# A change to a kernel

A Trainium2 kernel in raw Bass. Each change is traced through the code before it is run; then its result is given, and at the end why.

## The inputs

From the reference program:

~~~python
D_MODEL = 1024
BATCH = 1
SEQ = 256
DEPTH = 2
N_MIXERS = 2
N_A_LAYERS = (DEPTH + 1) // 2
N_B_LAYERS = DEPTH // 2
CHUNK = 128
GATE_WIDTH = D_MODEL
GATE_GROUPS = 8
GATE_GROUP_DIM = GATE_WIDTH // GATE_GROUPS
WINDOW_DILATIONS = ((128, 1), (512, 4), (2048, 16))
N_DIL_GROUPS = len(WINDOW_DILATIONS)
ATT_HEADS = 8
HEAD_DIM = 64
ATT_WIDTH = ATT_HEADS * HEAD_DIM
N_BUCKETS = 32
MAX_EXACT = N_BUCKETS // 2
REL_MAX_DISTANCE = max(w for w, _ in WINDOW_DILATIONS)
D_FF = 4 * D_MODEL
EPS = 1e-6
NEG_INF = -1e30
CHUNK_2 = 64
POOL_WINDOWS = (2, 4, 8, 16)
N_POOL_GROUPS = len(POOL_WINDOWS)
POOL_GROUP_DIM = D_MODEL // N_POOL_GROUPS
CONV_WIDTH = 3
D_FF_2 = ((8 * D_MODEL // 3 + 255) // 256) * 256
N_SUB = 3
N_MOD = 3
RMS_EPS = 1e-6
N_POOL_LAYERS = (DEPTH + 1) // 2
N_CONV_LAYERS = DEPTH // 2
_drawn_inputs = setup_inputs
def setup_inputs(seed=0):
    out = dict(first_inputs(seed))
    for name, value in second_inputs(seed + 1).items():
        if name != "x":
            out[name + "_2"] = value
    return out
def setup_inputs(seed=0):
    import zlib
    import numpy as np
    out = dict(_drawn_inputs(seed))
    spreads = {}
    factors = {'a_ln_b': 4.474}
    for name, (base, spread) in spreads.items():
        noise = np.random.default_rng([zlib.crc32(name.encode()), seed]).standard_normal(out[name].shape)
        drawn = base * np.exp(spread * noise) if base else spread * noise
        out[name] = __import__('jax').numpy.asarray(drawn.astype(out[name].dtype))
    for name, factor in factors.items():
        out[name] = (out[name] * factor).astype(out[name].dtype)
    return out
~~~

## The kernel

This version passes the check below. Parts that the changes do not touch are left out, as marked.

~~~python
from contextlib import ExitStack
import math
import numpy as np
import concourse.bass as bass
from concourse import mybir
ALU = mybir.AluOpType
ACT = mybir.ActivationFunctionType
AX_X = mybir.AxisListType.X
F32 = mybir.dt.float32
F32R = mybir.dt.float32r
P = 128
D = 1024
KT = D // P
TOKENS = 256
TT = TOKENS // P
SLAB = 2048
UPK = 4
UPN = SLAB // UPK
DOWNK = SLAB // D
RING = 3
FILL = 4
# ... lines 22 to 32 left out
NG = len(WINDOWS)
N_BUCKETS = 32
VLEN = 3 * P
NEG_INF = -1e30
GROUPS = 8
# ... lines 38 to 44 stand in the diff
    ROWS[_name] = (sum(n for _, n in ROWS.values()), _n)
N_ROWS = sum(n for _, n in ROWS.values())
MLP_BODIES = (MLP_CHUNKS - 2) // MLP_BODY
ADA_AT = {"mlp0": 0, "qkv": MLP_CHUNKS, "mlp1": MLP_CHUNKS + 2, "ffn0": ADA_UNITS, "ffn1": ADA_UNITS + FFN_CHUNKS - 2}
MODS = {"mlp1": (0,), "ffn0": (1, 2), "ffn1": (3,), "ffn2": (4, 5)}
MOD_FILLS = 2 * KT // FILL
GATES = {"ffn0": (0, 1), "ffn1": (2,), "ffn2": (3, 4), "ffn3": (5,)}
GATE_HALF = {sub: n for subs in GATES.values() for n, sub in enumerate(subs)}
FFN_AT = {"ffn0": 0, "ffn1": 1, "ffn2": 2, "ffn3": 3}
def tr_of(u):
    return 3 * (u // 2) + u % 2
def bucket_masks():
    m = np.zeros((N_BUCKETS + 1, NG, VLEN), np.float32)
    exact = N_BUCKETS // 2
    longest = max(w for w, _ in WINDOWS)
    for g, (window, dil) in enumerate(WINDOWS):
        for i in range(VLEN):
            d = TOKENS - 1 - i
            if d < 0 or d % dil or d // dil > window // dil:
                m[N_BUCKETS, g, i] = NEG_INF
                continue
            b = d if d < exact else min(
# ... lines 67 to 72 stand in the diff
def mid_fill(p, name, c):
    return p.tr + NORM_FILLS + TT * c + (MOD_FILLS * len(MODS.get(name, ())) if c else 0)
def plan():
    def fused(name, slabs, chunks):
        fills = NORM_FILLS + TT * chunks + MOD_FILLS * len(MODS.get(name, ()))
        return name, slabs * chunks, chunks, fills, TT * chunks, 1
    parts = [
# ... lines 80 to 83 left out
        fused("mlp0", 4, MLP_CHUNKS),
        ("qkv", 18, 9, NORM_FILLS + 6 * TT, 0, 1),
        ("attn", 0, 0, 3 * HEADS, 0, 0),
        ("attn_out", 2, 0, TT, TT, 0),
# ... lines 88 to 94 stand in the diff
        ("conv_out", 4, 0, 2 * KT, 0, 0),
        fused("ffn3", 3, FFN_CHUNKS),
        ("final2", 0, 0, 0, 0, 1),
    ]
    at, c = {}, [0, 0, 0, 0, 0]
    for name, *n in parts:
        at[name] = Phase(*c)
        c = [a + b for a, b in zip(c, n)]
    at["end"] = Phase(*c)
    return at
# ... lines 105 to 111 stand in the diff
    with ctx:
        def sb(name, shape, dt=F32):
            return ctx.enter_context(nc.sbuf_tensor(name, shape, dt))
        def sem(name):
            return ctx.enter_context(nc.semaphore(name))
        raw = sb("raw", [P, RING, SLAB])
        w_hi = sb("w_hi", [P, RING, SLAB], F32R)
        w_lo = sb("w_lo", [P, RING, SLAB], F32R)
        ada_raw = sb("ada_raw", [P, 2, SLAB])
        ada_acc = sb("ada_acc", [P, ADA_COLS])
        res = sb("res", [P, TT, D])
        xn = sb("xn", [P, TT, D])
        xT_hi = sb("xT_hi", [P, KT, TOKENS], F32R)
        xT_lo = sb("xT_lo", [P, KT, TOKENS], F32R)
# ... lines 126 to 131 left out
        ones = sb("ones", [P, P])
# ... lines 133 to 140 left out
        mod = sb("mod", [P, 3, 2 * KT])
        gain = sb("gain", [P, 3, KT])
# ... lines 143 to 148 left out
        region = sb("region", [P, 10752])
        g_u = region[:, 0:2048].rearrange("p (t n) -> p t n", t=TT)
        g_v = region[:, 2048:4096].rearrange("p (t n) -> p t n", t=TT)
        ln_g = region[:, 4096:5120]
        ln_b = region[:, 5120:6144]
        ws_raw = region[:, 6144:7168].rearrange("p (g n) -> p g n", g=GROUPS)
        ws_T = region[:, 7168:8192].rearrange("p (g n) -> p g n", g=GROUPS)
        rows = region[0:N_ROWS, 8192:8320]
        rows_b = region[0:72, 8320:8576].rearrange("p (l n) -> p l n", l=2)
        rel = region[0:N_BUCKETS + 1, 8576:8600]
        mask_sb = region[0:N_BUCKETS + 1, 8600:8600 + NG * VLEN].rearrange("p (g n) -> p g n", g=NG)
        bias_v = region[0:HEADS, 8600:8600 + NG * VLEN]
        qkT = region[:, 0:6144].rearrange("p (f n) -> p f n", f=24)
        v_tok = region[:, 6144:9216].rearrange("p (t n) -> p t n", t=TT)
# ... lines 163 to 176 stand in the diff
        tr_ps = ctx.enter_context(nc.psum_tensor("tr_ps", [P, 2, 512], F32))
        raw_landed = [sem(f"raw_landed{i}") for i in range(RING)]
        ada_landed = [sem(f"ada_landed{i}") for i in range(2)]
        x_landed, small_landed = sem("x_landed"), sem("small_landed")
        ln_landed, mask_landed = sem("ln_landed"), sem("mask_landed")
        bias_stored = sem("bias_stored")
        bias_landed = [sem(f"bias_landed{i}") for i in range(2)]
        row_landed, gF_landed, ps_landed = sem("row_landed"), sem("gF_landed"), sem("ps_landed")
        ws_landed, o_ready = sem("ws_landed"), sem("o_ready")
        out_stored = sem("out_stored")
        hi_ready, lo_ready, slab_used = sem("hi_ready"), sem("lo_ready"), sem("slab_used")
        ada_step = sem("ada_step")
        consts_ready, ws_masked = sem("consts_ready"), sem("ws_masked")
        up0_ready, acc0_ready = sem("up0_ready"), sem("acc0_ready")
        tr_ready, tr_hi, tr_read = sem("tr_ready"), sem("tr_hi"), sem("tr_read")
        xT_ready = sem("xT_ready")
        res_ready, sumsq_ready, rstd_ready = ([sem(f"{n}{t}") for t in range(TT)]
                                              for n in ("res_ready", "sumsq_ready", "rstd_ready"))
        xn_ready = sem("xn_ready")
        msq_ready = sem("msq_ready")
        gelu_done, relu_done, mlp_mid = sem("gelu_done"), sem("relu_done"), sem("mlp_mid")
        var_ready, ln_rstd, vn_ready, mix_ready, gated = (sem("var_ready"), sem("ln_rstd"), sem("vn_ready"),
                                                          sem("mix_ready"), sem("gated"))
        cond_ready = sem("cond_ready")
        bias_ps_ready, bias_sb_ready = sem("bias_ps_ready"), sem("bias_sb_ready")
        qkv_copied = sem("qkv_copied")
        score_ready, logit_ready, max_ready, prob_ready = (sem("score_ready"), sem("logit_ready"), sem("max_ready"),
                                                           sem("prob_ready"))
        pv_ready = sem("pv_ready")
# ... lines 206 to 212 stand in the diff
        dve_step = sem("dve_step")
        block = ctx.enter_context(nc.Block())
        NORM = {n: at[n].norm for n in ("gate_in", "mlp0", "qkv", "mlp1", "final1", "ffn0", "pool", "ffn1", "ffn2",
                                        "conv_in", "ffn3", "final2")}
        XN = {n: i for i, n in enumerate(n for n in NORM if n != "final1")}
        XT = {n: i for i, n in enumerate(n for n in XN if n not in ("pool", "final2"))}
        SUBS = ["ffn0", "pool", "ffn1", "ffn2", "conv_in", "ffn3"]
# ... lines 220 to 224 left out
        def load_bias(eng, h):
            skew = bass.AP(tensor=bias_rows.tensor, offset=h * NG * VLEN, ap=[[1, P], [VLEN, NG], [1, TOKENS]])
            eng.dma_start(bias_t[:, h % 2], skew).then_inc(bias_landed[h % 2], 16)
        @block.sync
        def _(sp):
            sp.dma_start(res[:, :, :], x.rearrange("b (t p) n -> p (b t) n", p=P)).then_inc(x_landed, 16)
# ... lines 231 to 236 left out
            for name, (r0, n) in ROWS.items():
                sp.dma_start(rows[r0:r0 + n, :], srcs[name]).then_inc(small_landed, 16)
            sp.dma_start(rows_b, ada_b_2.rearrange("l (k p) -> k l p", p=P)).then_inc(small_landed, 16)
            sp.dma_start(ws_raw, a_w_s[0].rearrange("g t s -> t g s")).then_inc(ws_landed, 16)
            def load(g, src, view):
                n = g if isinstance(g, int) else None
                slot = (g if n is not None else g[0]) % RING
                if n is not None:
                    if n >= RING:
                        sp.wait_ge(hi_ready, n - RING + 1)
                        sp.wait_ge(lo_ready, n - RING + 1)
                else:
                    sp.wait_ge(hi_ready, g[1] + (g[0] - RING + 1))
                    sp.wait_ge(lo_ready, g[1] + (g[0] - RING + 1))
                dst = view(raw[:, slot, :])
                for h in range(2):
# ... lines 253 to 257 left out
                    sp.dma_start(dst[part], src[part]).then_inc(raw_landed[slot], 16)
# ... lines 259 to 264 left out
            for n, chunk in enumerate((2, 3, 0, 1)):
# ... lines 266 to 268 left out
                if n == 1:
                    sp.dma_start(ln_g, a_ln_g.to_broadcast([P, D])).then_inc(ln_landed, 16)
                    sp.dma_start(ln_b, a_ln_b.to_broadcast([P, D])).then_inc(ln_landed, 16)
                    sp.dma_start(rel[0:N_BUCKETS, :], rel_bias).then_inc(mask_landed, 16)
                    sp.dma_start(mask_sb, masks).then_inc(mask_landed, 16)
# ... lines 274 to 293 left out
            sp.wait_ge(bias_sb_ready, 1)
            sp.dma_start(bias_rows.rearrange("(h n) -> h n", h=HEADS), bias_v).then_inc(bias_stored, 16)
# ... lines 296 to 301 left out
            sp.wait_ge(bias_stored, 16)
            g = at["attn_out"].slab
            load(g, down_src(b_w_out[0], 0), down_view)
            sp.wait_ge(xn_ready, 2 * XN["qkv"] + 2)
# ... lines 306 to 309 left out
            sp.wait_ge(xn_ready, 2 * XN["mlp1"] + 2)
            sp.dma_start(gF, final_norm_g.rearrange("(a n) -> a n", a=1).to_broadcast([P, D])).then_inc(gF_landed, 16)
            def gate_rows(layer):
                if layer:
                    sp.wait_ge(res_ready[1], NORM["ffn2"])
                for s in range(3):
                    sp.dma_start(gate_B[:, s, :], ada_b_2[layer:layer + 1, (3 * s + 2) * D:(3 * s + 3) * D]
                                 .to_broadcast([P, D])).then_inc(row_landed, 16)
            def ffn(name, idx, rows_of=None):
                g0 = at[name].slab
                layer, which = divmod(idx, 2)
                w_in, w_out = ffn_w_in_2[layer, which], ffn_w_out_2[layer, which]
                for j in range(2):
                    for s in range(2):
                        load(g0 + 2 * j + s, ffn_src(w_in, s, j * HALF), ffn_view)
                if rows_of is not None:
                    gate_rows(rows_of)
                load(g0 + 4, down_src(w_out, 0), down_view)
                with sp.Fori(0, FFN_CHUNKS - 2) as i:
                    for s in range(2):
# ... lines 330 to 335 stand in the diff
                 lambda r: r.rearrange("p (k n) -> p k n", k=KT))
            ffn("ffn1", 1)
            ffn("ffn2", 2, 1)
            g = at["conv_in"].slab
# ... lines 340 to 346 left out
            ffn("ffn3", 3)
            sp.dma_start(gF, final_g_2.rearrange("(a n) -> a n", a=1).to_broadcast([P, D])).then_inc(gF_landed, 16)
            for t in range(TT):
                sp.wait_ge(xn_ready, 2 * XN["final2"] + t + 1)
                sp.dma_start(out[0, t * P:(t + 1) * P, :], xn[:, t, :]).then_inc(out_stored, 16)
            sp.wait_ge(out_stored, 16 * TT)
        @block.gpsimd
        def _(pool):
# ... lines 355 to 366 stand in the diff
                                    base=1 - P, pattern=[[1, P]], channel_multiplier=1).then_inc(consts_ready, 1)
            pool.wait_ge(ws_landed, 16)
            nc.gpsimd.affine_select(out=ws_raw, in_=ws_raw, compare_op=ALU.is_ge, fill=0.0, base=0,
                                    pattern=[[0, GROUPS], [-1, P]], channel_multiplier=1).then_inc(ws_masked, 1)
            def inverse_root(src, dst, ready):
                nc.gpsimd.tensor_tensor(dst, src, neg_half[:, 0:1], ALU.pow).then_inc(ready, 1)
            scaled = [0]
            def root_of(src, scale, t, ready):
                nc.gpsimd.tensor_scalar(msq[:, t:t + 1], src, scale, EPS, ALU.mult, ALU.add).then_inc(msq_ready, 1)
# ... lines 376 to 392 left out
        def _(act):
            def split_hi(slot, n):
# ... lines 395 to 404 left out
                nc.scalar.activation(w_hi[:, slot, :], raw[:, slot, :], ACT.Copy).then_inc(hi_ready, 1)
            def ahead(g, i=None, per=0):
                n = g + RING
                split_hi(n % RING, n if i is None else (n, i, per))
            def plus(i, k, per=1):
                return k if i is None else i * per + k
            def hi_part(dst, tr, i=None, per=0):
                act.wait_ge(tr_ready, plus(i, tr + 1, per))
                src = tr_ps[:, tr % 2, 0:dst.shape[1] * P].rearrange("p (f n) -> p f n", n=P)
                nc.scalar.activation(dst, src, ACT.Copy).then_inc(tr_hi, 1)
# ... lines 415 to 421 left out
            def norm_out(name, t, gain_of):
                for b in range(KT // FILL):
                    fill = at[name].tr + (KT // FILL) * t + b
                    act.wait_ge(tr_ready, fill + 1)
                    for q in range(FILL):
                        k = b * FILL + q
                        scale, bias = gain_of(k)
                        dst, src = xn[:, t, k * P:(k + 1) * P], tr_ps[:, fill % 2, q * P:(q + 1) * P]
# ... lines 430 to 433 left out
                    a.then_inc(tr_read, 1)
            def enter(name, gain_of, before=(), after=(), sub=None):
# ... lines 436 to 440 left out
                if sub is not None:
                    act.wait_ge(mod_ready, sub + 1)
# ... lines 443 to 462 left out
            c0 = ROWS["c"][0]
# ... lines 464 to 469 left out
            for c in range(4):
                ahead(g)
                dst = (g_v, g_u)[c // 2]
# ... lines 473 to 487 left out
            def mlp(name):
                p = at[name]
                m0 = 0 if name == "mlp0" else MLP_CHUNKS
                unit0 = ADA_AT[name]
# ... lines 492 to 566 left out
            def copy_probs(u):
                for a in range(1 + u % 2):
                    tr = p.tr + tr_of(u) + a
                    act.wait_ge(tr_ready, tr + 1)
                    if a == 0 and u >= 2:
                        act.wait_ge(pv_ready, u - 1)
                    nc.scalar.activation((mid, pre)[u % 2][:, :, :].rearrange("p t n -> p (t n)")[:, a * 384:(a + 1) * 384],
                                         tr_ps[:, tr % 2, 0:384], ACT.Copy).then_inc(tr_read, 1)
# ... lines 575 to 584 left out
            def affine(sub):
                s = sub % 3
                return lambda k: (gain[:, s, k:k + 1], mod[:, s, k:k + 1])
            def ffn(name):
                p = at[name]
                unit0 = ADA_AT.get(name)
                def gates(c, t, g, i=None):
                    if t == 0:
                        act.wait_ge(up0_ready, plus(i, p.up + c + 1))
                    else:
                        act.wait_ge(slab_used, plus(i, g + 2, 3))
                    nc.scalar.activation(pre[:, t, 0:HALF], up_ps[:, t, 0:HALF], ACT.Silu).then_inc(silu_done, 1)
                def transposed(c, i=None, f0=0):
                    for t in range(TT):
                        hi_part(hT_hi[:, f0:f0 + 2, t * P:(t + 1) * P], mid_fill(p, name, c) + t, i, 2)
                def begin(c, g, i=None):
                    unit = None if unit0 is None or c < 2 else unit0 + c - 2
                    if unit is not None:
                        load_ada(unit, 0, i, 1)
                    ahead(g, i, 3)
                    if unit is not None:
                        load_ada(unit, 1, i, 1)
                    for t in range(TT):
                        gates(c, t, g, i)
                    ahead(g + 1, i, 3)
                def step(c, g, i=None):
                    begin(c, g, i)
                    transposed(c, i)
                    ahead(g + 2, i, 3)
                g = p.slab
                gates(0, 0, g)
                ahead(g)
                gates(0, 1, g)
                ahead(g + 1)
                transposed(0)
                step(1, g + 2)
                with act.Fori(0, FFN_CHUNKS - 3) as i:
                    step(2, g + 5, i)
                begin(FFN_CHUNKS - 1, g + 3 * FFN_CHUNKS - 4)
                transposed(FFN_CHUNKS - 1, f0=2)
# ... lines 625 to 634 stand in the diff
            ffn("ffn2")
            enter("conv_in", affine(4), [last("conv_in") - 1], [last("conv_in")], 4)
            p = at["conv_in"]
            g = p.slab
            for c in range(6):
                ahead(g)
                if c // 2 != 1:
                    dst = xn if c < 2 else b_tok
# ... lines 643 to 651 left out
                if c == 4:
                    for k in range(KT):
                        act.wait_ge(tr_ready, at["conv_out"].tr + k + 1)
                        nc.scalar.activation(uT[:, k, CONV_W - 1:], tr_ps[:, (at["conv_out"].tr + k) % 2, 0:TOKENS],
                                             ACT.Copy).then_inc(tr_read, 1)
            for k in range(0, KT, 2):
                act.wait_ge(tr_read, at["conv_out"].tr + KT + k + 2)
                nc.scalar.activation(xT_hi[:, k:k + 2, :], conv[:, k:k + 2, :], ACT.Copy).then_inc(conv_hi, 1)
# ... lines 660 to 665 left out
        def _(dve):
            steps = [0]
            def own(ins):
                ins.then_inc(dve_step, 1)
                steps[0] += 1
                dve.wait_ge(dve_step, steps[0])
            def plus(i, k, per=1):
                return k if i is None else i * per + k
            def split_lo(slot, n):
# ... lines 675 to 684 left out
                nc.vector.tensor_tensor(w_lo[:, slot, :], raw[:, slot, :], w_hi[:, slot, :].bitcast(F32),
                                        ALU.subtract).then_inc(lo_ready, 1)
            def ahead(g, i=None, per=0):
                n = g + RING
                split_lo(n % RING, n if i is None else (n, i, per))
            def lo_part(hi, lo, tr, h, i=None, per=0):
                dve.wait_ge(tr_hi, plus(i, h + 1, per))
                src = tr_ps[:, tr % 2, 0:lo.shape[1] * P].rearrange("p (f n) -> p f n", n=P)
                nc.vector.tensor_tensor(lo, src, hi.bitcast(F32), ALU.subtract).then_inc(tr_read, 1)
# ... lines 694 to 697 left out
            def norm_split(name, t):
                for b in range(KT // FILL):
                    dve.wait_ge(tr_read, at[name].tr + (KT // FILL) * t + b + 1)
# ... lines 701 to 704 left out
                    nc.vector.tensor_tensor(lo, src, hi.bitcast(F32), ALU.subtract).then_inc(xT_ready, 1)
# ... lines 706 to 722 left out
            def ada(u, s, i=None, per=0):
                col = plus(i, (u % ADA_UNITS) * UPN, per * UPN)
                dst = ada_acc[:, bass.ds(col, UPN)]
                dve.wait_ge(ada_landed[s], plus(i, 16 * (u + 1), 16 * per))
                for q in range(UPK):
                    k = s * UPK + q
                    src = ada_raw[:, s, q * UPN:(q + 1) * UPN]
                    if k == 0:
                        a = nc.vector.tensor_scalar(dst, src, cond[:, k:k + 1], None, ALU.mult)
                    else:
                        dve.wait_ge(ada_step, plus(i, 8 * u + k, 8 * per))
                        a = nc.vector.scalar_tensor_tensor(out=dst, in0=src, scalar=cond[:, k:k + 1], in1=dst,
                                                           op0=ALU.mult, op1=ALU.add)
                    a.then_inc(ada_step, 1)
            def modulation(name, sub):
                layer, s = divmod(sub, 3)
                fill = mid_fill(at[name], name, 0) + TT + MOD_FILLS * MODS[name].index(sub)
# ... lines 740 to 752 left out
            def residual(g, product, gate=None, sub=None):
                def products(t):
# ... lines 755 to 765 left out
                    nc.vector.tensor_tensor(res[:, t, :], res[:, t, :], src, ALU.add).then_inc(res_ready[t], 1)
                return products
            last = lambda name: at[name].slab - 1
            for n, dst in ((0, vecT[:, :]), (1, adabT[:, 0, :]), (2, adabT[:, 1, :])):
                dve.wait_ge(tr_ready, n + 1)
                nc.vector.tensor_copy(dst, tr_ps[:, n % 2, 0:dst.shape[1]]).then_inc(tr_read, 1)
            dve.wait_ge(tr_read, 3)
# ... lines 773 to 779 left out
            for c in range(4):
                ahead(g)
                if c == 1:
                    p = at["positions"]
                    for q in range(GROUPS):
                        dve.wait_ge(tr_ready, p.tr + q + 1)
                        nc.vector.tensor_copy(ws_T[:, q, :], tr_ps[:, (p.tr + q) % 2, 0:P]).then_inc(tr_read, 1)
# ... lines 787 to 800 left out
                if c == 2:
                    dve.wait_ge(ln_landed, 32)
                    for t in range(TT):
# ... lines 804 to 807 left out
                        nc.vector.tensor_tensor(g_v[:, t, :], g_v[:, t, :], ln_b, ALU.add).then_inc(vn_ready, 1)
# ... lines 809 to 820 left out
            for n in range(NORM_FILLS):
                t, b = divmod(n, KT // FILL)
                tiles = (slice(None), slice(b * FILL, (b + 1) * FILL), slice(t * P, (t + 1) * P))
                lo_part(xT_hi[tiles], xT_lo[tiles], p.tr + n, p.split + n)
# ... lines 825 to 827 left out
            def mlp(name):
                p = at[name]
                unit0 = ADA_AT[name]
                h0 = p.split
                def transposed(c, i=None, cper=0):
                    for t in range(TT):
                        tiles = (slice(None), slice(None), slice(t * P, (t + 1) * P))
# ... lines 835 to 844 stand in the diff
                            for sub in MODS.get(name, ()):
                                modulation(name, sub)
                        ahead(g + s, i, 4 * per)
                        ada(unit0 + c, s, i, per)
# ... lines 849 to 860 left out
            with dve.Fori(0, 2) as i:
                for b in range(3):
                    g = p.slab + 2 * b
                    ahead(g, i, 6)
                    for c in ((), (0,), (1, 2))[b]:
                        for t in range(TT):
                            tr = tr0 + TT * c + t
                            dve.wait_ge(tr_ready, i * (3 * TT) + (tr + 1))
                            nc.vector.tensor_copy(qkT[:, bass.ds(i * 12 + 4 * c, 4), t * P:(t + 1) * P],
                                                  tr_ps[:, tr % 2, :].rearrange("p (f n) -> p f n", n=P))\
                                .then_inc(tr_read, 1)
# ... lines 872 to 879 left out
            def logits(u):
# ... lines 881 to 885 left out
                if u >= 2:
                    dve.wait_ge(tr_ready, at["attn"].tr + tr_of(u - 1))
                dst = xn[:, t, 0:NG * nk].rearrange("p (g n) -> p g n", g=NG)
                nc.vector.scalar_tensor_tensor(
                    out=dst, in0=acc[:, t, 0:NG * TOKENS].rearrange("p (g n) -> p g n", g=NG)[:, :, 0:nk],
                    scalar=HD ** -0.5, in1=bias_t[:, h % 2, :, TOKENS - nk:TOKENS], op0=ALU.mult,
                    op1=ALU.add).then_inc(logit_ready, 1)
                dve.wait_ge(logit_ready, u + 1)
                nc.vector.tensor_reduce(mx[:, u:u + 1], xn[:, t, 0:NG * nk], AX_X, ALU.max).then_inc(max_ready, 1)
                dve.wait_ge(max_ready, 2 * u + 1)
                nc.vector.tensor_scalar(nmx[:, u:u + 1], mx[:, u:u + 1], -1.0, None, ALU.mult).then_inc(max_ready, 1)
            def attended(u):
# ... lines 898 to 901 left out
                nc.vector.tensor_scalar(o_tok[:, t, h * HD:(h + 1) * HD], up_ps[:, t, h * HD:(h + 1) * HD],
                                        rden[:, u:u + 1], None, ALU.mult).then_inc(o_ready, 1)
# ... lines 904 to 910 left out
            for t in range(TT):
                tiles = (slice(None), slice(None), slice(t * P, (t + 1) * P))
# ... lines 913 to 915 left out
            def final(name, dst, t, ready):
                dve.wait_ge(rstd_ready[t], NORM[name] + 1)
                nc.vector.scalar_tensor_tensor(out=dst[:, t, :], in0=res[:, t, :], scalar=rstd[:, t:t + 1],
                                               in1=gF, op0=ALU.mult, op1=ALU.mult).then_inc(ready, 1)
            def affine(sub):
                s = sub % 3
                return lambda k: (gain[:, s, k:k + 1], mod[:, s, k:k + 1])
            def gate(sub):
                s = sub % 3
                half = GATE_HALF[sub]
                dve.wait_ge(gate_ps_ready, sub + 1)
                dve.wait_ge(row_landed, 48 * (sub // 3 + 1))
                a = nc.vector.tensor_tensor(gate_B[:, s, :], acc[:, half, :], gate_B[:, s, :], ALU.add)
                if SUBS[sub] == "pool":
                    own(a)
# ... lines 931 to 937 stand in the diff
                h0 = p.split
                def gated_mid(c, i=None, tiles=range(TT)):
                    for t in tiles:
                        dve.wait_ge(silu_done, plus(i, 2 * (f0 + c) + t + 1, 2))
                        nc.vector.tensor_tensor(mid[:, t, 0:HALF], pre[:, t, 0:HALF], up_ps[:, t, HALF:UPN],
                                                ALU.mult).then_inc(ffn_mid, 1)
                def transposed(c, i=None, f=0):
                    for t in range(TT):
# ... lines 946 to 955 stand in the diff
                    ahead(g + 1, i, 3)
                    if c == 1:
                        for m in MODS.get(name, ())[1:]:
                            modulation(name, m)
                def rest(c, i=None):
                    if unit0 is not None and c >= 2:
                        ada(unit0 + c - 2, 1, i, 1)
                def step(c, g, i=None):
                    begin(c, g, i)
                    transposed(c, i)
                    rest(c, i)
                    ahead(g + 2, i, 3)
                g = p.slab
                gated_mid(0, tiles=[0])
                ahead(g)
                gated_mid(0, tiles=[1])
                ahead(g + 1)
# ... lines 973 to 978 stand in the diff
                begin(FFN_CHUNKS - 1, g + 3 * FFN_CHUNKS - 4)
                transposed(FFN_CHUNKS - 1, f=2)
                return lambda: rest(FFN_CHUNKS - 1)
            def block_norm(t):
                dve.wait_ge(gF_landed, 16)
                final("final1", res, t, res_ready[t])
# ... lines 985 to 1034 stand in the diff
            g = p.slab
            q = at["conv_out"]
            for c in range(6):
                ahead(g)
                if c // 2 == 1:
                    for t in range(TT):
                        cols = slice((c % 2) * UPN, (c % 2 + 1) * UPN)
# ... lines 1042 to 1046 left out
                        nc.vector.tensor_tensor(xn[:, t, cols], xn[:, t, cols], up_ps[:, t, :], ALU.mult)\
# ... lines 1048 to 1050 left out
                if c == 4:
                    w0 = ROWS["convw"][0]
                    for j in reversed(range(CONV_W)):
                        for k in range(KT):
                            tap = vecT[:, w0 + KT * j + k:w0 + KT * j + k + 1]
                            if j == CONV_W - 1:
                                dve.wait_ge(tr_read, q.tr + k + 1)
# ... lines 1058 to 1065 left out
            def conv_split(k):
                dve.wait_ge(conv_hi, k // 2 + 1)
                nc.vector.tensor_tensor(xT_lo[:, k:k + 2, :], conv[:, k:k + 2, :], xT_hi[:, k:k + 2, :].bitcast(F32),
                                        ALU.subtract).then_inc(conv_lo, 1)
            for k in range(KT):
                tr = q.tr + KT + k
                dve.wait_ge(tr_ready, tr + 1)
                nc.vector.tensor_tensor(conv[:, k, :], conv[:, k, :], tr_ps[:, tr % 2, 0:TOKENS], ALU.mult)\
                    .then_inc(tr_read, 1)
# ... lines 1075 to 1088 left out
        def _(pe):
            def plus(i, k, per=1):
                return k if i is None else i * per + k
            def mm(dst, a, b, start=False, stop=False):
                return nc.tensor.matmul(dst, a, b, start=start, stop=stop, skip_group_check=True)
# ... lines 1094 to 1126 left out
            def down_slab(g, hi, lo, k0, start, i=None, per=0, ready=None):
                pe.wait_ge(lo_ready, plus(i, g + 1, per))
                for t in range(TT):
                    if ready is not None:
                        pe.wait_ge(tr_read, plus(i, ready[0] + (t + 1) * ready[1], ready[2]))
                    last = down_tile(g, t, hi, lo, k0, start, False)
                last.then_inc(slab_used, 1)
            def down_last(g, hi, lo, k0, start, ready=None):
                for t in range(TT):
                    if ready is not None:
                        pe.wait_ge(tr_read, ready[0] + (t + 1) * ready[1])
# ... lines 1138 to 1145 left out
            def bank(tr, i=None, per=0):
                if tr >= 2:
                    pe.wait_ge(tr_read, plus(i, tr - 1, per))
                return tr_ps[:, tr % 2, :]
            def turn(src, t, f0, n, tr, i=None, per=0, order=ident):
                dst = bank(tr, i, per)
# ... lines 1152 to 1157 left out
                last.then_inc(tr_ready, 1)
            def turn_tokens(src, f, tr, i=None, per=0, order=None):
                dst = bank(tr, i, per)
                for t in range(TT):
                    tile = src[:, t, f * P:(f + 1) * P]
                    if order is None:
                        last = nc.tensor.transpose(dst[:, t * P:(t + 1) * P], tile, ident)
                    else:
                        last = mm(dst[:, t * P:(t + 1) * P], tile, order, start=True, stop=True)
                last.then_inc(tr_ready, 1)
            def turn_norm(name, t):
                pe.wait_ge(xn_ready, 2 * XN[name] + t + 1)
                if t == 0:
                    pe.wait_ge(tr_read, at[name].tr)
                for b in range(KT // FILL):
                    turn(xn, t, b * FILL, FILL, at[name].tr + (KT // FILL) * t + b)
            def first_chunk(name):
# ... lines 1175 to 1177 left out
                for t in range(TT):
                    for s in range(2):
# ... lines 1180 to 1182 left out
                        last = up_tile(g + s, s, t)
                        if t == 1:
                            last.then_inc(slab_used, 1)
                        elif s == 0:
# ... lines 1187 to 1193 stand in the diff
                    pe.wait_ge(tr_read, n - 1)
                w = src.shape[0]
                nc.tensor.transpose(tr_ps[:, n % 2, 0:w], src, ident[0:w, 0:w]).then_inc(tr_ready, 1)
            g = at["gate_in"].slab
            first_chunk("gate_in")
            for c in range(1, 4):
                up_chunk(g + 2 * c, free=(gelu_done, 2 * (c - 1) + 1, 0))
                if c == 1:
                    p = at["positions"]
                    pe.wait_ge(ws_masked, 1)
                    pe.wait_ge(tr_read, p.tr)
                    for q in range(GROUPS):
                        nc.tensor.transpose(bank(p.tr + q)[:, 0:P], ws_raw[:, q, :], ident).then_inc(tr_ready, 1)
                    pe.wait_ge(mask_landed, 32)
                    for n in range(NG):
                        c0 = n * VLEN
                        while c0 < (n + 1) * VLEN:
# ... lines 1211 to 1213 left out
                            c0 = c1
# ... lines 1215 to 1230 left out
            def modulation(name, sub, half):
                fill = mid_fill(at[name], name, 0) + TT + MOD_FILLS * MODS[name].index(sub)
                pe.wait_ge(ada_step, 8 * ((sub // 3) * ADA_UNITS + 6 * (sub % 3) + 4))
                for q in range(half * MOD_FILLS // 2, (half + 1) * MOD_FILLS // 2):
                    dst = bank(fill + q)
# ... lines 1236 to 1238 left out
                    last.then_inc(tr_ready, 1)
# ... lines 1240 to 1337 left out
            def gate(sub):
                s = sub % 3
                pe.wait_ge(ada_step, 8 * ((sub // 3) * ADA_UNITS + 6 * s + 6))
# ... lines 1341 to 1345 left out
            def ffn(name, sub):
# ... lines 1347 to 1383 left out
                pe.wait_ge(tr_read, ready + 2)
# ... lines 1385 to 1388 left out
                pe.wait_ge(tr_read, ready + 3)
                down_tile(gb + 3, 0, hT_hi, hT_lo, 2, False, True).then_inc(acc0_ready, 1)
                down_tile(gb + 2, 1, hT_hi, hT_lo, 0, False, False, [1]).then_inc(slab_used, 1)
                pe.wait_ge(tr_read, ready + 4)
# ... lines 1393 to 1405 stand in the diff
                        for n, (x_part, w_part) in enumerate(((xT_hi, w_hi), (xT_hi, w_lo), (xT_lo, w_hi))):
                            last = mm(acc[:, t, q * 256:(q + 1) * 256], x_part[:, k, t * P:(t + 1) * P],
                                      w_part[:, slot, k * 256:(k + 1) * 256], start=(kk == 0 and n == 0),
                                      stop=(kk == 1 and n == 2))
# ... lines 1410 to 1412 left out
            ffn("ffn1", 2)
            ffn("ffn2", 3)
# ... lines 1415 to 1428 left out
            pe.wait_ge(tr_read, q.tr + KT)
# ... lines 1430 to 1436 left out
            ffn("ffn3", 5)
# ... lines 1438 to 1440 left out
def kernel(**inputs):
# ... lines 1442 to 1444 left out
    arrays, args = {}, []
    for name in _INS:
        a = np.ascontiguousarray(inputs[name])
        arrays[f"in_{name}"] = a
        args.append(nc.dram_tensor(f"in_{name}", a.shape, mybir.dt.from_np(a.dtype), kind="ExternalInput").ap())
# ... lines 1450 to 1455 stand in the diff
~~~

## The check

Each version is built for the chip and then run in the instruction-level simulator with its race detector on. The run must end, and the outputs must be finite and agree with the reference within bounds. A version can fail by a data race, a semaphore race, a deadlock, NaN or inf, wrong values, a read of memory that it has not written, or a refusal by the build. The simulator fills memory that was never written with NaN and refuses most reads of bytes that still belong to an earlier tile. The race detector takes semaphore waits and drains, with what follows from them, as order. Queue order serves between TensorE's matmuls and transposes, except in the row-tile case below; on another engine it does not order a compute instruction's write after an earlier compute instruction's read, whatever the distance. It also counts as data races, when nothing orders them, two engines on one PSUM bank and 32-partition quadrant, reads included; two matmuls from different row tiles of one tiling mode into one bank and quadrant; and two Pool instructions in which different Q7 cores both read or both write the same 16 partitions, the cores being counted from each operand's start partition. A wait on an engine's compute instruction covers its earlier compute instructions. Most reads of SBUF or PSUM bytes last written under another tensor's name are refused, padding included.

## Change 1, to the kernel above

~~~diff
--- before.py
+++ after.py
@@ -38,7 +38,7 @@
 ADA_COLS = 9 * D
 ADA_UNITS = ADA_COLS // UPN
 POOL_WINDOWS = (2, 4, 8, 16)
-PAD = 16
+POOLS = len(POOL_WINDOWS)
 CONV_W = 3
 ROWS = {}
 for _name, _n in (("mix", 2 * KT), ("mlp", 2 * KT), ("norm", 6 * KT), ("convw", CONV_W * KT), ("bs", GROUPS), ("c", KT)):
@@ -67,6 +67,14 @@
                 exact + int(math.log(d / exact) / math.log(longest / exact) * (N_BUCKETS - exact)), N_BUCKETS - 1)
             m[b, g, i] = 1.0
     return m
+def pool_weights():
+    full = np.zeros((len(POOL_WINDOWS), TOKENS, TOKENS), np.float64)
+    for n, window in enumerate(POOL_WINDOWS):
+        for t in range(TOKENS):
+            full[n, max(0, t + 1 - window):t + 1, t] = 1.0 / min(window, t + 1)
+            full[n, t, t] -= 1.0
+    both = np.concatenate([full[:, :P, :], full[:, P:, P:]], axis=2)
+    return np.ascontiguousarray(both.transpose(1, 0, 2).astype(np.float32))
 class Phase:
     def __init__(self, slab, up, tr, split, norm):
         self.slab, self.up, self.tr, self.split, self.norm = slab, up, tr, split, norm
@@ -88,7 +96,7 @@
         fused("mlp1", 4, MLP_CHUNKS),
         ("final1", 0, 0, 0, 0, 1),
         fused("ffn0", 3, FFN_CHUNKS),
-        ("pool", 1, 0, KT, 0, 1),
+        ("pool", 1, 0, POOLS, 0, 1),
         fused("ffn1", 3, FFN_CHUNKS),
         fused("ffn2", 3, FFN_CHUNKS),
         ("conv_in", 12, 6, NORM_FILLS, 0, 1),
@@ -105,7 +113,7 @@
 def build(nc, x, mix_norm_g, mlp_norm_g, final_norm_g, a_w_in, a_ln_g, a_ln_b, a_w_s, a_b_s, a_w_out,
           b_w_qkv, b_w_out, rel_bias, w_up, w_down, c_2, ada_w_2, ada_b_2, norm_g_2, ffn_w_in_2,
           ffn_w_out_2, pool_w_2, pool_scale_2, conv_w_in_2, conv_w_2, conv_w_out_2, final_g_2,
-          masks, bias_rows, out):
+          masks, means, bias_rows, out):
     at = plan()
     N_SLABS = at["end"].slab
     ctx = ExitStack()
@@ -163,14 +171,12 @@
         bias_t = region[:, 9216:10752].rearrange("p (b g n) -> p b g n", b=2, g=NG)
         gate_B = region[:, 0:3072].rearrange("p (s n) -> p s n", s=3)
         gF = region[:, 4096:5120]
-        hp = region[:, 4096:4096 + KT * (PAD + TOKENS)].rearrange("p (k n) -> p k n", k=KT)
-        pool_a = region[:, 6272:6272 + 2 * (PAD + TOKENS)].rearrange("p (k n) -> p k n", k=2)
-        pool_b = region[:, 6816:6816 + 2 * (PAD + TOKENS)].rearrange("p (k n) -> p k n", k=2)
-        ps_B = region[:, 7424:8448]
+        pool_y = region[:, 4096:6144].rearrange("p (k n) -> p k n", k=KT)
+        ps_B = region[:, 6144:7168]
+        pool_w = region[:, 7168:7168 + POOLS * 3 * P].rearrange("p (w n) -> p w n", w=POOLS)
         b_tok = region[:, 4096:6144].rearrange("p (t n) -> p t n", t=TT)
         uT = region[:, 6144:6144 + KT * (TOKENS + 2)].rearrange("p (k n) -> p k n", k=KT)
         conv = region[:, 8208:8208 + KT * TOKENS].rearrange("p (k n) -> p k n", k=KT)
-        rcp = sb("rcp", [P, PAD])
         o_tok = sb("o_tok", [P, TT, HEADS * HD])
         up_ps = ctx.enter_context(nc.psum_tensor("up_ps", [P, TT, UPN], F32))
         acc = ctx.enter_context(nc.psum_tensor("acc", [P, TT, D], F32))
@@ -206,7 +212,7 @@
         silu_done, ffn_mid = sem("silu_done"), sem("ffn_mid")
         mod_ready = sem("mod_ready")
         gate_ps_ready, gate_ready = sem("gate_ps_ready"), sem("gate_ready")
-        pooled, pool_hi, pool_lo = sem("pooled"), sem("pool_hi"), sem("pool_lo")
+        pool_landed, sums_ready, pool_lo = sem("pool_landed"), sem("sums_ready"), sem("pool_lo")
         conv_copied, u_ready, conv_y, conv_hi, conv_lo = (sem("conv_copied"), sem("u_ready"), sem("conv_y"),
                                                           sem("conv_hi"), sem("conv_lo"))
         conv_step = sem("conv_step")
@@ -330,6 +336,7 @@
                         load((g0 + 5 + s, i * 3), ffn_src(w_in, s, (i + 2) * HALF), ffn_view)
                     load((g0 + 7, i * 3), down_src(w_out, (i + 1) * HALF), down_view)
                 load(g0 + 3 * FFN_CHUNKS - 1, down_src(w_out, (FFN_CHUNKS - 1) * HALF), down_view)
+            sp.dma_start(pool_w, means).then_inc(pool_landed, 16)
             sp.dma_start(ps_B, pool_scale_2.to_broadcast([P, D])).then_inc(ps_landed, 16)
             ffn("ffn0", 0, 0)
             load(at["pool"].slab, pool_w_2[0].rearrange("g (k p) n -> p (g k) n", p=P),
@@ -355,12 +362,9 @@
             nc.gpsimd.memset(flip[:, :, :], 0.0).then_inc(consts_ready, 1)
             nc.gpsimd.memset(ones[:, :], 1.0).then_inc(consts_ready, 1)
             nc.gpsimd.memset(neg_half[:, :], -0.5).then_inc(consts_ready, 1)
-            for t in range(PAD):
-                m = nc.gpsimd.memset(rcp[:, t:t + 1], 1.0 / (t + 1))
-            m.then_inc(consts_ready, 1)
+            pool.wait_ge(consts_ready, 3)
+            nc.gpsimd.memset(rel[N_BUCKETS:N_BUCKETS + 1, :], 1.0).then_inc(consts_ready, 1)
             pool.wait_ge(consts_ready, 4)
-            nc.gpsimd.memset(rel[N_BUCKETS:N_BUCKETS + 1, :], 1.0).then_inc(consts_ready, 1)
-            pool.wait_ge(consts_ready, 5)
             nc.gpsimd.affine_select(out=ident, in_=ident, compare_op=ALU.not_equal, fill=1.0, base=0,
                                     pattern=[[-1, P]], channel_multiplier=1).then_inc(consts_ready, 1)
             nc.gpsimd.affine_select(out=flip[:, 0, :], in_=flip[:, 0, :], compare_op=ALU.not_equal, fill=1.0,
@@ -625,10 +629,15 @@
             enter("ffn0", affine(0), [last("ffn0") - 1], [last("ffn0")], 0)
             ffn("ffn0")
             enter("pool", None, [last("pool") - 1], [last("pool")])
-            for q in range(len(POOL_WINDOWS)):
-                act.wait_ge(pooled, q + 1)
-                nc.scalar.activation(xT_hi[:, 2 * q:2 * q + 2, :], pool_a[:, :, 0:TOKENS], ACT.Copy)\
-                    .then_inc(pool_hi, 1)
+            for q in range(POOLS):
+                fill = at["pool"].tr + q
+                act.wait_ge(tr_ready, fill + 1)
+                act.wait_ge(mod_ready, 2)
+                for f in range(2):
+                    k = 2 * q + f
+                    a = nc.scalar.activation(pool_y[:, k, :], tr_ps[:, fill % 2, f * TOKENS:(f + 1) * TOKENS],
+                                             ACT.Copy, scale=gain[:, 1, k:k + 1])
+                a.then_inc(tr_read, 1)
             enter("ffn1", affine(2), (), [last("ffn1")], 2)
             ffn("ffn1")
             enter("ffn2", affine(3), [last("ffn2") - 1], [last("ffn2")], 3)
@@ -835,10 +844,10 @@
                         lo_part(hT_hi[tiles], hT_lo[tiles], mid_fill(p, name, c) + t, h0 + 2 * c + t, i, 2 * cper)
                 g = p.slab
                 ahead(g)
+                ada(unit0, 0)
                 ahead(g + 1)
                 transposed(0)
-                for s in range(2):
-                    ada(unit0, s)
+                ada(unit0, 1)
                 def step(c, g, i=None, per=0):
                     for s in range(2):
                         if (c, s) == (1, 1):
@@ -931,7 +940,7 @@
                     dve.wait_ge(ps_landed, 16)
                     a = nc.vector.tensor_tensor(gate_B[:, s, :], gate_B[:, s, :], ps_B, ALU.mult)
                 a.then_inc(gate_ready, 1)
-            def ffn(name, sub):
+            def ffn(name, sub, carried=None):
                 p = at[name]
                 f0 = FFN_AT[name] * FFN_CHUNKS
                 unit0 = ADA_AT.get(name)
@@ -946,10 +955,10 @@
                         tiles = (slice(None), slice(f, f + 2), slice(t * P, (t + 1) * P))
                         lo_part(hT_hi[tiles], hT_lo[tiles], mid_fill(p, name, c) + t, h0 + 2 * c + t, i, 2)
                 def begin(c, g, i=None):
-                    ahead(g, i, 3)
                     if c == 1:
                         for m in MODS.get(name, ())[:1]:
                             modulation(name, m)
+                    ahead(g, i, 3)
                     if unit0 is not None and c >= 2:
                         ada(unit0 + c - 2, 0, i, 1)
                     gated_mid(c, i)
@@ -973,6 +982,8 @@
                 transposed(0)
                 for m in GATES[name]:
                     gate(m)
+                if carried is not None:
+                    carried()
                 step(1, g + 2)
                 with dve.Fori(0, FFN_CHUNKS - 3) as i:
                     step(2, g + 5, i)
@@ -985,50 +996,23 @@
             enter("ffn0", residual(last("ffn0"), 3), [last("ffn0") - 1], [last("ffn0")], block_norm)
             rest = ffn("ffn0", 0)
             enter("pool", residual(last("pool"), 4, 0.5, 0), [last("pool") - 1], [last("pool")])
-            rest()
-            p = at["pool"]
-            for k in range(KT):
-                scale, bias = affine(1)(k)
-                if k == 0:
-                    nc.vector.memset(hp[:, :, 0:PAD], 0.0)
-                    nc.vector.memset(pool_a[:, :, 0:PAD], 0.0)
-                    own(nc.vector.memset(pool_b[:, :, 0:PAD], 0.0))
-                dve.wait_ge(tr_ready, p.tr + k + 1)
-                nc.vector.tensor_scalar(hp[:, k, PAD:], tr_ps[:, (p.tr + k) % 2, 0:TOKENS], scale, bias, ALU.mult,
-                                        ALU.add).then_inc(tr_read, 1)
-            dve.wait_ge(tr_read, p.tr + KT)
-            W = PAD + TOKENS
-            for q, window in enumerate(POOL_WINDOWS):
-                h = hp[:, 2 * q:2 * q + 2, :]
-                if q:
-                    dve.wait_ge(pool_lo, q)
-                    own(nc.vector.memset(pool_a[:, :, 0:PAD], 0.0))
-                cur, lag = h, 1
-                nxt = [pool_a, pool_b]
-                if (q + 1) % 2 == 1:
-                    nxt = [pool_b, pool_a]
-                n = 0
-                while lag < window:
-                    dst = nxt[n % 2]
-                    own(nc.vector.tensor_tensor(dst[:, :, lag:W], cur[:, :, lag:W], cur[:, :, 0:W - lag], ALU.add))
-                    cur, lag, n = dst, 2 * lag, n + 1
-                assert cur is pool_b
-                own(nc.vector.scalar_tensor_tensor(out=pool_a[:, :, 0:TOKENS], in0=cur[:, :, PAD:W],
-                                                   scalar=1.0 / window, in1=h[:, :, PAD:W], op0=ALU.mult,
-                                                   op1=ALU.subtract))
-                for kk in range(2):
-                    own(nc.vector.tensor_tensor(pool_a[:, kk, 0:window - 1], cur[:, kk, PAD:PAD + window - 1],
-                                                rcp[:, 0:window - 1], ALU.mult))
-                nc.vector.tensor_tensor(pool_a[:, :, 0:window - 1], pool_a[:, :, 0:window - 1],
-                                        h[:, :, PAD:PAD + window - 1], ALU.subtract).then_inc(pooled, 1)
-                dve.wait_ge(pool_hi, q + 1)
-                nc.vector.tensor_tensor(xT_lo[:, 2 * q:2 * q + 2, :], pool_a[:, :, 0:TOKENS],
-                                        xT_hi[:, 2 * q:2 * q + 2, :].bitcast(F32), ALU.subtract).then_inc(pool_lo, 1)
+            dve.wait_ge(sums_ready, 1)
+            for q in range(POOLS):
+                dve.wait_ge(tr_read, at["pool"].tr + q + 1)
+                k = slice(2 * q, 2 * q + 2)
+                for f in range(2):
+                    n = 2 * q + f
+                    y = pool_y[:, n, :]
+                    a = nc.vector.scalar_tensor_tensor(out=y, in0=up_ps[:, q // 2, (q % 2) * TOKENS:(q % 2 + 1) * TOKENS],
+                                                       scalar=mod[:, 1, n:n + 1], in1=y, op0=ALU.mult, op1=ALU.add)
+                own(a)
+                own(nc.vector.tensor_copy(xT_hi[:, k, :], pool_y[:, k, :]))
+                nc.vector.tensor_tensor(xT_lo[:, k, :], pool_y[:, k, :], xT_hi[:, k, :].bitcast(F32), ALU.subtract)\
+                    .then_inc(pool_lo, 1)
             enter("ffn1", residual(last("ffn1"), 5, 1.0, 1), (), [last("ffn1")])
-            rest = ffn("ffn1", 2)
+            rest = ffn("ffn1", 2, rest)
             enter("ffn2", residual(last("ffn2"), 6, 0.5, 2), [last("ffn2") - 1], [last("ffn2")])
-            rest()
-            ffn("ffn2", 3)
+            ffn("ffn2", 3, rest)
             enter("conv_in", residual(last("conv_in"), 7, 0.5, 3), [last("conv_in") - 1], [last("conv_in")])
             p = at["conv_in"]
             own(nc.vector.memset(uT[:, :, 0:CONV_W - 1], 0.0))
@@ -1187,7 +1171,7 @@
                             turn_norm(name, 1)
                         else:
                             last.then_inc(up0_ready, 1)
-            pe.wait_ge(consts_ready, 7)
+            pe.wait_ge(consts_ready, 6)
             pe.wait_ge(small_landed, 16 * (len(ROWS) + 1))
             for n, src in ((0, rows), (1, rows_b[:, 0, :]), (2, rows_b[:, 1, :])):
                 if n >= 2:
@@ -1393,13 +1377,27 @@
                 down_tile(gb + 3, 1, hT_hi, hT_lo, 2, False, True).then_inc(slab_used, 1)
             ffn("ffn0", 0)
             p = at["pool"]
+            pe.wait_ge(pool_landed, 16)
+            for q in range(POOLS):
+                dst = up_ps[:, q // 2, (q % 2) * TOKENS:(q % 2 + 1) * TOKENS]
+                mm(dst[:, 0:P], ones[:, :], pool_w[:, q, 0:P], start=True, stop=True)
+                mm(dst[:, P:TOKENS], ones[:, :], pool_w[:, q, P:TOKENS], start=True)
+                last = mm(dst[:, P:TOKENS], ones[:, :], pool_w[:, q, TOKENS:], stop=True)
+            last.then_inc(sums_ready, 1)
             pe.wait_ge(xn_ready, 2 * XN["pool"] + 2)
-            for k in range(KT):
-                turn_tokens(xn, k, p.tr + k)
+            for q in range(POOLS):
+                dst = bank(p.tr + q)
+                for f in range(2):
+                    tiles = [xn[:, t, (2 * q + f) * P:(2 * q + f + 1) * P] for t in range(TT)]
+                    c0 = f * TOKENS
+                    mm(dst[:, c0:c0 + P], tiles[0], pool_w[:, q, 0:P], start=True, stop=True)
+                    mm(dst[:, c0 + P:c0 + TOKENS], tiles[0], pool_w[:, q, P:TOKENS], start=True)
+                    last = mm(dst[:, c0 + P:c0 + TOKENS], tiles[1], pool_w[:, q, TOKENS:], stop=True)
+                last.then_inc(tr_ready, 1)
             pe.wait_ge(lo_ready, p.slab + 1)
             slot = p.slab % RING
             for t in range(TT):
-                for q in range(len(POOL_WINDOWS)):
+                for q in range(POOLS):
                     pe.wait_ge(pool_lo, q + 1)
                     for kk in range(2):
                         k = 2 * q + kk
@@ -1450,6 +1448,7 @@
     masks = nc.inline_tensor(bucket_masks(), "bucket_masks").ap()
     bias_rows = nc.dram_tensor("bias_rows", (HEADS * NG * VLEN,), F32).ap()
     out = nc.dram_tensor("out", (1, TOKENS, D), F32, kind="ExternalOutput").ap()
-    build(nc, *args, masks, bias_rows, out)
+    means = nc.inline_tensor(pool_weights(), "pool_weights").ap()
+    build(nc, *args, masks, means, bias_rows, out)
     r = run_bass_kernel_spmd(nc, [arrays], core_ids=[0])
     return r.results[0]["out"]
~~~

### Trace

1. Inventory of the hunks.
   - `PAD` gives way to `POOLS` = 4. `pool_weights()` is new.
   - The plan gives "pool" 4 tr fills instead of 8.
   - `build` gains `means`. Region views `pool_y`, `ps_B` and `pool_w` are re-laid, and `rcp` is gone.
   - `pooled`/`pool_hi` are replaced by `pool_landed`/`sums_ready`.
   - SP loads `pool_w` before ffn0. The Pool engine loses one `consts_ready` step, so PE waits for 6.
   - ACT scales pool fills into `pool_y`.
   - In mlp, DVE's `ada(unit0, 0)` moves between two `ahead` calls. In ffn, the first modulation moves before `ahead(g)`. `rest` is carried into the next ffn.
   - DVE's pool body is rewritten. PE adds column sums in `up_ps` and window matmuls in `tr_ps`. The host call passes `means`.

2. Weight shape and values. `full` is [4,256,256], indexed source then destination. `full[:, :P, :]` has 256 columns and `full[:, P:, P:]` has 128; joined they are [4,128,384], transposed to [128,4,384]. `pool_w` is [P,4,384], which matches. For t=0 the weight is 1-1=0. For t=1, window 2, it is 1/2 on source 0 and 1/2-1 on source 1. For t=130, window 16, sources 115..129 carry 1/16 and source 130 carries 1/16-1, with 115..127 in columns P:256 and 128..130 in columns 256:384. The old code used `rcp` for t < window-1 and 1/window after that, so the values are the same.

3. Matmul orientation. The product is lhsT.T @ rhs, with lhsT = `xn[:, t, feature block]` (token by feature) and rhs token by destination. The output is feature by token, 128 x 256 per f, and two f fill a 512-column bank exactly. Token tile 1 contributes nothing to destinations 0..127, so its omission there is right.

4. Do the four `start` flags in one bank break a sum? Per the Trainium skill's PSUM page, first_mm clears bits over the whole bank but keeps data. Columns 0:128 are a complete single matmul. The next start writes 128:256 and its partner follows immediately with no start between them. The f=1 starts come after f=0 is complete. The same order holds for `up_ps` banks q//2. No partial sum is open across a clear.

5. Algebra. The old h was gain*xn + bias. The new y is gain*(W xn) from ACT, plus bias*(column sum of W) from `scalar=mod[:, 1, n:n + 1]`. The ones matmul puts the column sum on every partition. That is linear and equal; the sums are near zero. Feature block n=2q+f and bank slice (q//2, q%2) agree with PE's writes.

6. tr counters. `p.tr+q` for q=0..3 gives 4 `tr_ready` and 4 `tr_read` (`a.then_inc(tr_read, 1)` once per q), equal to the plan. Old 8 and new 4 are both even, so later `tr % 2` parity is unchanged. For q=2, `bank` waits `tr_read` >= p.tr+1, so ACT has read fill 0 of that bank. ACT reads one bank while PE writes the other.

7. Is gain[:,1] ready for ACT? MODS puts sub 1 in ffn0, and `act.wait_ge(mod_ready, 2)` matches the printed `sub + 1` convention. DVE's read of `mod[:, 1]` follows `tr_read`, which followed `mod_ready` 2, so it is ordered too. Later rewrites of slot 1 (sub 4 in ffn2) come after both readers: ACT through `tr_read`, DVE through `own`.

8. DVE pool body. The two scalar_tensor_tensor each have one PSUM input and one SBUF input, which is legal. `own(a)` on f=1 covers f=0. The tensor_copy to `xT_hi` is owned before the subtract reads it. `pool_lo` reaches 4, and PE waits q+1. `xT_hi` was last read by PE in ffn0; `sums_ready` lies after those matmuls. DVE's next `xT_hi` write (ffn1) follows PE's pool matmuls through the norm chain.

9. Does the early write to `up_ps` hit a reader? The last ffn0 readers are ACT's Silu and DVE's `gated_mid`. Their results pass through mid to `tr_ready` and `tr_read`, and PE waits `tr_read, ready + 4` before the final tiles. So they are done. `enter("pool")` now runs beside these matmuls; its residual and square-sum scratch lines are left out, so a use of `up_ps` there cannot be excluded. The printed residual uses `res` and `src`. PE's ffn1 write of `up_ps` follows `pool_lo` 4, which covers DVE's reads.

10. Region bytes. `pool_w` spans 7168:8704, inside `v_tok` (6144:9216) and old staging. SP reaches its DMA after `xn_ready, 2 * XN["mlp1"] + 2`, so attention has finished with `v_tok`. `ps_B` at 6144:7168 is covered likewise. `pool_y` at 4096:6144 overlaps `gF`, whose final1 read precedes the ffn0 norm, hence also PE's pool fills and ACT's write. `gate_B` ends at 3072. The conv views at 6144 and above are touched in conv_in, after PE's reads of `pool_w` and DVE's of `ps_B`.

11. `consts_ready`. Three memsets give 3, the `rel` memset gives 4, and two affine_selects give 5 and 6. Before, `rcp` made it 7. PE's 6 is right and covers `ones`. Waits on other left-out lines are not visible.

12. Can moving modulation before `ahead(g)` deadlock? At c=1 it delays `lo_ready` for slab p+5, first used by up chunk 2. That chunk overwrites `up_ps` and needs `gated_mid(1)`, which DVE already issued after modulation in the old order. PE therefore had to issue this modulation before up chunk 2. Down 0 uses slab 4, supplied by the earlier `ahead(g + 1)`. No cycle.

13. Carried rest. FFN_CHUNKS is 11; ffn0 handles units 18..26, ffn1 27..35. After ffn0, `ada_step` stands at 8*26+4=212. In ffn1, gate 2 needs 144 and modulation 3 needs 8*22=176; both are met. Carried runs before step(1), and unit 27 starts at c=2. For ffn2: 284 against gate 4's 240 and modulation 5's 272. The last gate, in ffn3, needs 288, reached by carried in ffn2. The delayed unit 26 writes columns of unit 8, while gate 2 reads units 16 and 17. Disjoint.

14. mlp's `ada(unit0, 0)` before `ahead(g + 1)`: it needs `ada_landed[0]`. ACT's load for this unit stands in left-out lines. If that load waited on slab g+4 or on the chunk-0 split there would be a cycle; nothing printed shows one. Each half-unit's 4 steps and their order are unchanged.

15. ACT `Copy` with a [P,1] scale reads PSUM and writes SBUF; the ScalarE page allows a per-partition pointer scale. The fp32 matmul operands are both SBUF F32. The call order `masks, means, bias_rows, out` matches the signature.

16. Weighing: no fault follows from printed lines. The riskiest new access is the column sums in `up_ps`, closed by the ffn0 `tr_read` waits before and `pool_lo` after. The residual risks are ACT's unseen ada load in mlp and unseen norm scratch. The forecast is a pass.

Verdict before the run: it passes the check (chance of passing: 77 in 100).

### Result

The version passed the check.

## Why change 1 passed

A near version failed with a data race:

~~~text
RaceCondition: Serialization hazard (Pool instruction with Q7 core 2 writing SBUF partitions 32-47 then Pool instruction with Q7 core 0 writing SBUF partitions 32-47): the earlier instruction is Pool instruction #7 and engine Pool is only synchronized with Pool instructions through #4 when the current instruction issues; two Q7 cores both reading, or both writing, the same 16 SBUF partitions at the same time can corrupt data and hang the Pool engine (seen on trn2 hardware). Make the Pool engine wait for the earlier instruction's completion before it issues the current one.
Earlier instruction:
[cut]
~~~

From that version to this one:

~~~diff
--- before.py
+++ after.py
@@ -363,4 +363,5 @@
             nc.gpsimd.memset(ones[:, :], 1.0).then_inc(consts_ready, 1)
             nc.gpsimd.memset(neg_half[:, :], -0.5).then_inc(consts_ready, 1)
+            pool.wait_ge(consts_ready, 3)
             nc.gpsimd.memset(rel[N_BUCKETS:N_BUCKETS + 1, :], 1.0).then_inc(consts_ready, 1)
             pool.wait_ge(consts_ready, 4)
~~~

The easiest break is the Pool start-up. The old `rcp` memsets ended in an increment to 4, and `pool.wait_ge(consts_ready, 4)` held back the `rel` memset. With `rcp` gone, the memsets of `flip`, `ones` and `neg_half` raise `consts_ready` to 3, and the new `pool.wait_ge(consts_ready, 3)` takes over that duty before `rel[N_BUCKETS:N_BUCKETS + 1, :]` is written.

That operand starts at partition 32, and the cores are counted from the operand's start, so core 0 writes in group 32-47. In a memset starting at partition 0, core 2 serves that group. The near version lacks only the wait for 3. Its message names exactly this pair of cores, with Pool synchronized only through #4 and the earlier write being #7. The message's printed part does not give #7's operand; it is likely one of the three memsets just before.

The deciding rule comes from the message: different Q7 cores both writing the same 16 partitions need a completion wait. The GPSIMD page agrees that consecutive Pool instructions are no barrier between cores. The following wait for 4 orders `rel` before the `affine_select` on `ident`, and PE's wait for 6 matches three memsets, `rel` and two selects.

The trace in hindsight. The forecast was right. The pass rested on steps 4, 6, 9, 10 and 13, whose recounts hold: `pool_w` ends at 8704, `ada_step` stands at 212 and then 284, and gate 5 needs 288, which the carried half supplies. Step 11 counted `consts_ready` correctly but tested only totals. It never asked which Q7 cores write partitions 32-47 or what `pool.wait_ge(consts_ready, 3)` orders, so the most fragile line went unexamined. Steps 9 and 14 left doubts on unprinted lines, the norm scratch and ACT's ada load; the simulator pass settles both for the checker. On a chip they are not run.

To carry over. When a removed Pool instruction carried the increment that a wait relied on, check that a Pool write starting at another partition still waits for the earlier memsets, counting Q7 cores from each operand's start, and not just that the semaphore totals add up.
